# A change to a kernel

A Trainium2 kernel in raw Bass. Each change is traced through the code before it is run; then its result is given, and at the end why.

## The inputs

From the reference program:

~~~python
D_MODEL = 1024
BATCH = 1
SEQ = 1024
DEPTH = 1
DEC_BATCH = 8
DEC_SEQ = 1
PAST_LEN = 8192
PAGE_SIZE = 128
MIX_WIDTH = D_MODEL
SSM_WIDTH = MIX_WIDTH // 2
CONV_WIDTH = MIX_WIDTH - SSM_WIDTH
SSM_GROUP = 16
N_SSM_GROUPS = SSM_WIDTH // SSM_GROUP
SSM_STATE = 64
CONV_K = 3
CONV_HEADS = 8
D_FF = 2816
IN_PROJ_WIDTH = SSM_WIDTH + 3 * CONV_WIDTH
EPS = 1e-6
DT_MIN = 1e-3
DT_MAX = 1e-1
kernel_name = "hymba_s5_shortconv_macaron_step"
~~~

The reference program's inputs, by name, type and shape:

~~~text
x_prompt: float32 [1, 1024, 1024]
x_sample: float32 [8, 1, 1024]
state_ssm_re: float32 [1, 8, 32, 64]
state_ssm_im: float32 [1, 8, 32, 64]
state_conv: float32 [1, 8, 2, 512]
ffn1_norm: float32 [1, 1024]
ffn1_w_gate: float32 [1, 1024, 2816]
ffn1_w_up: float32 [1, 1024, 2816]
ffn1_w_down: float32 [1, 2816, 1024]
mix_norm: float32 [1, 1024]
w_in: float32 [1, 1024, 2048]
ssm_lambda_re: float32 [1, 32, 64]
ssm_lambda_im: float32 [1, 32, 64]
ssm_log_dt: float32 [1, 32]
ssm_b_re: float32 [1, 32, 64, 16]
ssm_b_im: float32 [1, 32, 64, 16]
ssm_c_re: float32 [1, 32, 16, 64]
ssm_c_im: float32 [1, 32, 16, 64]
ssm_d: float32 [1, 512]
ssm_w_glu: float32 [1, 512, 512]
ssm_b_glu: float32 [1, 512]
conv_w: float32 [1, 3, 512]
w_out: float32 [1, 1024, 1024]
ffn2_norm: float32 [1, 1024]
ffn2_w_gate: float32 [1, 1024, 2816]
ffn2_w_up: float32 [1, 1024, 2816]
ffn2_w_down: float32 [1, 2816, 1024]
final_norm: float32 [1024]
~~~

## The kernel

This version passes the check below. Parts that the changes do not touch are left out, as marked.

~~~python
from contextlib import ExitStack
import numpy as np
import concourse.bass as bass
from concourse import mybir
F32 = mybir.dt.float32
F32R = mybir.dt.float32r
ALU = mybir.AluOpType
ACT = mybir.ActivationFunctionType
P = 128
D = 1024
DC = D // P
SEQ = 1024
DEC = 8
S8 = 8
NK = SEQ // S8
NT = SEQ + DEC
TB = 3
TW = NT // TB
QW = TW // 4
NPAIR = TB * DC // 2
XN = TB * DC
FF = 2816
NF = FF // P
W = 512
WC = W // P
# ... lines 26 to 28 left out
NS = 64
# ... lines 30 to 32 left out
YC = DEC + NK
# ... lines 34 to 40 left out
        self.slot, self.before = slot, before
# ... lines 42 to 47 left out
    def weigh(name, slot, times=1):
        weights[name] = (slot, loaded[slot])
        loaded[slot] += times
    def add(name, slot, weighted=False, times=1, weights_in=None):
# ... lines 52 to 59 left out
    for j, slot in enumerate((2, 1, 0, 1)):
# ... lines 61 to 83 left out
UNITS, WEIGHTS = plan()
# ... lines 85 to 91 left out
DOWN1, DOWNC, DOWNS = 0, NF, NF + WC
TILES = TB * DC
# ... lines 94 to 100 left out
PASSES = 2 * PAIRS2
A11, A12, A21, A22, S1, S2, S3, S4 = range(8)
B13, B23, B11, B21, B22, T1, T2, T3, T4 = range(9)
PRODUCTS = {"V1a": (A11, B13, "v", True, False), "V1b": (A12, B23, "v", False, True),
            "M1": (A11, B11, "x", True, True), "M2": (A12, B21, "y", True, True),
            "M6": (S2, T2, "x", True, True), "M5": (S1, T1, "v", True, True),
            "M7": (S3, T3, "x", True, True), "V2a": (A21, B13, "y", True, False),
            "M3": (S4, B22, "v", True, True), "M4": (A22, T4, "x", True, True),
# ... lines 109 to 132 stand in the diff
    q, r = divmod(n, 6)
    return TB - 1 - r // 2, 2 * q + r % 2
TILE_AFTER = [1 + 43 * n // TILES for n in range(TILES)]
def hybrid_trunk(nc, a, o):
    ctx = ExitStack()
    def sb(name, shape, dt=F32, stack=ctx):
        return stack.enter_context(nc.sbuf_tensor(name, shape, dt))
    def sem(name):
        return ctx.enter_context(nc.semaphore(name))
    def dram(name, shape):
        return nc.dram_tensor(name, shape, F32, kind="Internal").ap()
    with ctx:
# ... lines 145 to 153 left out
        RAW = sb("RAW", [P, 3, D])
# ... lines 155 to 158 left out
        S = sb("S", [P, NT])
        T = sb("T", [P, NT])
# ... lines 161 to 175 left out
        XD = sb("XD", [DEC, D], F32, st)
# ... lines 177 to 180 left out
        T2RAW = sb("T2RAW", [P, 4, TW], F32, st)
        sb("over_HH", [P, 2 * NT - 4 * TW], F32, st)
        st2 = ExitStack()
        B12 = sb("B12", [P, 4, TW], F32, st2)
# ... lines 185 to 212 left out
        AST = [sb(f"AST{n}", [P, 512], F32, st) for n in range(2)]
# ... lines 214 to 238 left out
        X = sb("X", [P, S8, D], F32, st)
# ... lines 240 to 263 left out
        UH, UL, UR = [None] * 8, [None] * 8, [None] * 8
# ... lines 265 to 289 left out
        def xh(u):
            return XHM[:, u] if u < 6 else XHX[:, u - 6]
        def xl(u):
            return XLM[:, u] if u < 6 else XLX[:, u - 6]
        def xr(u):
            return XRM[:, u] if u < 6 else XRX[:, u - 6]
# ... lines 296 to 299 left out
        AB = [[PAIRS[0][:, 0:512], PAIRS[0][:, 512:1024], PAIRS[2][:, 0:512]],
              [PAIRS[1][:, 0:512], PAIRS[1][:, 512:1024], PAIRS[2][:, 512:1024]]]
        DB = [ctx.enter_context(nc.psum_tensor(f"bank_down{b}", [P, 512], F32)) for b in range(2)]
# ... lines 303 to 315 left out
        gate_done = sem("gate_done")
# ... lines 317 to 327 left out
        xn_tmp = sem("xn_tmp")
# ... lines 329 to 368 left out
        small_out = sem("small_out")
        st_out = sem("st_out")
        gf_in = sem("gf_in")
# ... lines 372 to 377 stand in the diff
        xu_hi = sem("xu_hi")
        t_made = sem("t_made")
        xu_ready = [sem(f"xu_ready_{u}") for u in range(9)]
        products = sem("products")
        copied = sem("copied")
        summed = sem("summed")
        silu_done = sem("silu_done")
        h_raw = sem("h_raw")
# ... lines 386 to 393 left out
        block = ctx.enter_context(nc.Block())
# ... lines 395 to 400 left out
        BANK = [{"x": AB[g][0], "y": AB[g][1], "v": AB[g][2]} for g in range(2)]
        def gated(block):
            return (S, T)[block[0]][:, cols(block[1])]
# ... lines 404 to 441 left out
        def take(eng, unit, bank=0):
# ... lines 443 to 462 left out
        def _(sp):
            def load(slot, n, src):
                if not (isinstance(n, int) and n == 0):
                    sp.wait_ge(w_split[slot], n)
                dst = RAW[:, slot, :]
                if len(src.shape) == 3:
                    dst = dst.rearrange("p (c m) -> p c m", m=P)[:, 0:src.shape[1]]
# ... lines 470 to 535 left out
            for j in range(WC):
                q = slice(4 * j, 4 * j + 4)
                sp.dma_start(T0[:, q], T0D[:, q]).then_inc(y_tab[j], 16)
                for g2 in range(2):
                    half = slice(g2 * NS, (g2 + 1) * NS)
# ... lines 541 to 568 left out
            for j in range(2, WC):
                load_named(("glu", j))
                load(2, DOWNS + j - 1, down_rows(a["w_out"][0], j - 1))
            load(*WEIGHTS["last_s"], down_rows(a["w_out"][0], 3))
            wide = [a[name][0].rearrange("(c p) m -> p c m", p=P) for name in ("ffn2_w_gate", "ffn2_w_up")]
            def load_unit(t, k):
# ... lines 575 to 612 stand in the diff
                        sp.wait_ge(xn_tmp, 3 * XN)
                    load_quarter(4 * p)
                if t + 2 < PASSES:
                    load_unit(t + 2, A21)
                if g == 0:
                    load_quarter(4 * p + 1)
                    load_quarter(4 * p + 2)
# ... lines 620 to 626 stand in the diff
                sp.wait_ge(out_done, n + 1)
                if s < S8:
                    sp.dma_start(y_rows[:, s, :], OUT[:, n % 4, :]).then_inc(y_out[n % 4], 16)
# ... lines 630 to 634 left out
        def _(pe):
            def product3(out, wh, wl, xh, xl, first, last):
                pe.matmul(out, wh, xh, start=first, stop=False)
                pe.matmul(out, wh, xl, start=False, stop=False)
                return pe.matmul(out, wl, xh, start=False, stop=last)
# ... lines 640 to 643 left out
            def down_tile(d, par, tb, j):
                slot = down_weights(d)[0]
                out, free = down_bank(d, DC * tb + j)
                if isinstance(d, int) and d == 0 and tb == 0 and j < 2:
                    pe.wait_ge(par_free, 3)
                elif isinstance(free, Unit):
                    pe.wait_ge(banks_free[free.slot], free.full(2))
                else:
                    pe.wait_ge(down_free, free)
# ... lines 653 to 663 left out
            def project(unit, weight, xh=XH, xl=XL, k=DC, x_wait=None, down=None):
                slot, number = weight
# ... lines 666 to 683 left out
            def project_two(units, weights, k, after):
                for tb in range(TB):
                    for unit in units:
                        bank_wait(unit, tb)
                    for group in (((0, 1),) if k > 0 and tb < TB - 1 else ((0,), (1,))):
                        if tb == 0:
                            for n in group:
                                slot, number = weights[n]
# ... lines 692 to 704 left out
            def norm_sums(free, k, pairs):
                for m in pairs:
                    tb, n = divmod(m, DC // 2)
                    if n == 0:
                        pe.wait_ge(banks_free[free.slot], free.full(tb))
                    pe.wait_ge(acc_done, NPAIR * (k - 1) + m + 1)
                    for q in range(4):
                        last = pe.matmul(AB[1][tb][0:QW, TW + q:TW + q + 1], pair_of(k, m)[:, q * QW:(q + 1) * QW],
                                         ONES[:, 0:1], start=n == 0 and q == 0, stop=n == DC // 2 - 1 and q == 3)
                    last.then_inc(sums_done, 1)
            def norm_spread(k, tb):
                n = TB * (k - 1) + tb
                pe.wait_ge(rcp_done, n + 1)
                for q in range(4):
                    last = pe.matmul(AB[1][tb][:, q * QW:(q + 1) * QW], RQ[:, n, q:q + 1].broadcast_to([QW, P]),
                                     IDENT[0:QW, 0:QW], start=True, stop=True)
                last.then_inc(spread_full, 1)
            def last_down(d, free, k):
                down_start(d)
                for tb in range(TB):
                    pe.wait_ge(h_ready, 3 * d + tb + 1)
                    for j in range(DC):
                        down_tile(d, d % 2, tb, j)
                        if tb == 1 and j == 0:
                            norm_sums(free, k, (0, 1))
                        if tb == 1 and j == 4:
                            norm_sums(free, k, (2, 3))
                        if tb == 2 and j == 0:
                            norm_spread(k, 0)
# ... lines 734 to 743 stand in the diff
                project_two((ug, uu), (WEIGHTS["gate" + which], FIRST_UP[which]), k, after)
                if between is not None:
                    between()
# ... lines 747 to 756 left out
            def keep_clock(bank, times):
                for n in range(times):
                    pe.transpose(bank[:, (n % 4) * P:(n % 4 + 1) * P], IDENT[:, :], IDENT[:, :])
# ... lines 760 to 771 left out
            def x_spread(s):
                m = P if s < S8 else DEC
                bank, earlier = x_bank(s)
# ... lines 775 to 802 left out
            after = last_down(DOWN1 + NF - 1, UNITS["up1"].at(NF - 1), 1)
# ... lines 804 to 835 left out
            for c in range(WC):
# ... lines 837 to 839 left out
                if c == 0:
                    keep_clock(DB[0], 60)
                    pe.wait_ge(u_in, 16 * 10)
                    for n, items in enumerate(V_BANKS):
                        unit, b = UNITS[("v", n // 3)], n % 3
                        bank_wait(unit, b)
                        for q, i in enumerate(items):
                            ri, g = divmod(i, GP)
                            for g2 in range(2):
                                half = slice(g2 * NS, (g2 + 1) * NS)
# ... lines 850 to 890 left out
            for j in range(WC):
                if j >= 2:
                    pe.wait_ge(down_free, TILES * (DOWNS + j - 2) + 20)
                project(UNITS[("glu", j)], WEIGHTS[("glu", j)], ZH, ZL, WC, x_wait=zw if j == 0 else None)
                if j >= 1:
# ... lines 896 to 905 stand in the diff
                pe.wait_ge(dq_ready, 4 * p + q + 1)
                pe.wait_ge(h_split, len(BLOCKS) * p + 6 - tb)
                at = TILES * p + n
                if at >= 2:
                    pe.wait_ge(pair_free, at - 1)
                hi, lo, _ = quarter(4 * p + q)
                out = DB[at % 2][:, 0:TW]
                for x in range(2):
# ... lines 914 to 970 stand in the diff
                m = NK if s < S8 else DEC
                for c in range(DC):
# ... lines 973 to 975 left out
            for n in range(TILES):
# ... lines 977 to 984 left out
        def _(act):
            def split_hi(slot, n, k=DC, unit=None, down=None):
# ... lines 987 to 991 left out
                act.activation(WH[:, slot, 0:k * P], RAW[:, slot, 0:k * P], ACT.Copy).then_inc(w_hi[slot], 1)
            def h_hi(d, par, tb, wait):
                act.wait_ge(*wait)
                if not (isinstance(d, int) and d < 2):
                    act.wait_ge(down_full, TILES * (d - 1))
                act.activation(HH[:, par, cols(tb)], T[:, cols(tb)], ACT.Copy).then_inc(hi_done, 1)
            def upper(k, i):
                tb, c = divmod(i, DC)
                act.wait_ge(xn_tmp, XN * k + i + 1)
                act.activation(XH[:, c, cols(tb)], ring(i), ACT.Copy).then_inc(xn_hi, 1)
            def spread(n, columns, src):
                act.wait_ge(spread_full, n + 1)
                act.activation(R[:, columns], src, ACT.Copy).then_inc(spread_free, 1)
            def x_upper(i, u):
# ... lines 1006 to 1014 stand in the diff
                    if t == 0:
                        act.wait_ge(gate_done, TB * WC)
# ... lines 1017 to 1025 stand in the diff
                        i = DC * tb + c
                        act.wait_ge(down_free, TILES * d + DC * tb + c + 1)
                        if i >= 6:
# ... lines 1029 to 1043 left out
                if k == 2:
                    act.wait_ge(unit_ready[A21], 1)
                    act.wait_ge(unit_ready[A22], 1)
# ... lines 1047 to 1069 left out
            def ffn(which, down):
                ug, uu = UNITS["gate" + which], UNITS["up" + which]
                wg, wu = GATE[which], UP[which]
                def silu(f, blocks=range(TB)):
                    for tb in blocks:
                        act.wait_ge(banks_full[0], ug.at(f).full(tb))
                        if not (isinstance(f, int) and f == 0):
                            act.wait_ge(banks_free[1], uu.at(f - 1).full(tb))
                        else:
                            take(act, ug, tb)
                            wait_xn(act, 0 if down == 0 else 2)
                        act.activation(S[:, cols(tb)], AB[0][tb][:, 0:TW], ACT.Silu).then_inc(banks_free[0], 1)
# ... lines 1082 to 1117 left out
            def x_rms(s):
                src, m = (X[:, s, :], P) if s < S8 else (XD[:, :], DEC)
# ... lines 1120 to 1162 left out
            def next_split(name):
                i = WEIGHTED.index(name)
                slot, number = WEIGHTS[name]
# ... lines 1166 to 1168 left out
            for j in range(WC):
                unit = UNITS[("u", j)]
                dst = (S, T)[j % 2]
# ... lines 1172 to 1183 left out
            for n in range(12):
# ... lines 1185 to 1190 left out
                else:
                    if n == 8:
                        act.wait_ge(disc_p, 5)
                    src = AB[unit.slot][b][0:32, :].rearrange("p (g n) -> p g n", n=P)
# ... lines 1195 to 1206 left out
            for c in range(WC):
# ... lines 1208 to 1220 left out
                if c == 0:
                    act.wait_ge(xs_zero, 1)
                    for n, items in enumerate(V_BANKS):
# ... lines 1224 to 1226 left out
                        src = AB[vu.slot][b][:, 0:len(items) * YC].rearrange("p (q n) -> p q n", n=YC)
# ... lines 1228 to 1255 left out
            act.activation(VO[:, :], AB[unit.slot][0][0:16, :], ACT.Copy).then_inc(banks_free[unit.slot], 3)
# ... lines 1257 to 1259 left out
            for tb in range(TB):
                for j in range(WC):
# ... lines 1262 to 1264 left out
                    act.activation(ZH[:, j, cols(tb)], ZT[:, j, cols(tb)], ACT.Copy).then_inc(z_hi, 1)
            split_hi(2, DOWNS, down=DOWNS - 1)
            for j in range(WC):
                unit = UNITS[("glu", j)]
                for tb in range(TB):
                    act.wait_ge(banks_full[unit.slot], unit.full(tb))
                    if j > 0:
                        act.wait_ge(gate_done, 3 * (j - 1) + tb + 1)
# ... lines 1273 to 1275 left out
                for tb in range(TB):
                    h_hi(DOWNS + j, j % 2, tb, (gate_done, 3 * j + tb + 1))
                if j < 2:
                    next_split(("glu", j + 2))
                if j == 3:
# ... lines 1281 to 1290 stand in the diff
                act.wait_ge(dq_in[quarter_slot(n)], 16 if n == 4 * PAIRS2 - 1 else 16 * (n // 3 + 1))
                act.activation(quarter(n)[0][:, :], quarter(n)[2][:, :], ACT.Copy).then_inc(dq_hi, 1)
            def silu(t, name, bank, block):
                act.wait_ge(products, products_after(t, name))
                act.activation(gated(block), BANK[0][bank][:, 0:TW], ACT.Silu).then_inc(silu_done, 1)
            def silu_sum(t, name, block):
                act.wait_ge(summed, sum_count(t, name))
                act.activation(gated(block), gated(block), ACT.Silu).then_inc(silu_done, 1)
            def copy_m1(t):
                act.wait_ge(products, products_after(t, "M1"))
                act.activation((gated, hidden)[t % 2]((0, 1)), BANK[t % 2]["x"][:, 0:TW], ACT.Copy).then_inc(copied, 1)
            def h_hi2(p, n):
# ... lines 1303 to 1334 stand in the diff
                    silu_sum(t, "C22", (1, 2))
                    unit_hi(t + 1, S3)
                    unit_hi(t + 1, A21)
                    quarter_hi(4 * p)
# ... lines 1339 to 1346 stand in the diff
                    if p >= 1:
                        act.wait_ge(pair_full, TILES * p)
                    h_hi2(p, 0)
                    copy_m1(t)
# ... lines 1351 to 1382 left out
        def _(dve):
            def f(t):
                return t.bitcast(F32)
# ... lines 1386 to 1414 left out
            def scaled(k, i):
                tb, c = divmod(i, DC)
                if k < 2 and i >= 6:
                    dve.wait_ge(*low_count(k, i - 6))
                dve.scalar_tensor_tensor(ring(i) if k < 2 else x_raw(i), HT[:, c, cols(tb)], GAIN[:, k, c:c + 1], R[:, cols(tb)], ALU.mult,
                                         ALU.mult).then_inc(xn_tmp, 1)
# ... lines 1421 to 1433 left out
            def norm(k, d, scale, splits=()):
# ... lines 1435 to 1461 left out
                def x_lower(i, u):
                    dve.wait_ge(xu_hi, i + 1)
                    dve.tensor_tensor(xl(u)[:, i % 4], x_raw(i), f(xh(u)[:, i % 4]), ALU.subtract).then_inc(xu_ready[u], 1)
                for i in range(3, DC):
# ... lines 1466 to 1472 stand in the diff
                    scaled(k, i)
# ... lines 1474 to 1502 stand in the diff
                def mul(n, tb):
                    if isinstance(n, int) and n == 0:
                        take(dve, uu, tb)
# ... lines 1506 to 1545 left out
            def parameters():
# ... lines 1547 to 1552 left out
                for ri in range(2):
                    dve.wait_ge(par_full, 2 + ri)
                    for g2 in range(2):
                        half = slice(g2 * NS, (g2 + 1) * NS)
                        src = DB[1 - ri][half, :].rearrange("p (g e c) -> p g e c", e=2, c=C16)[:, :, g2, :]
# ... lines 1558 to 1608 left out
            steps = [0]
# ... lines 1610 to 1702 left out
            def unit_lo(t, k):
                if k == A11:
                    dve.wait_ge(s_made, made_count(t, S3))
                if k == A12 or k == S2:
                    dve.wait_ge(s_made, made_count(t, S4))
                if k == S1:
                    dve.wait_ge(s_made, made_count(t, S2))
                dve.wait_ge(u_hi, hi_count(t, k))
                dve.tensor_tensor(UL[k][:, :], UR[k][:, :], f(UH[k][:, :]), ALU.subtract).then_inc(unit_ready[k], 1)
            def quarter_lo(n):
                dve.wait_ge(dq_hi, n + 1)
                hi, lo, raw = quarter(n)
                dve.tensor_tensor(lo[:, :], raw[:, :], f(hi[:, :]), ALU.subtract).then_inc(dq_ready, 1)
            def pair_add(p, n):
                tb, j = tile_of(p, n)
                at = TILES * p + n
                dve.wait_ge(pair_full, at + 1)
                dve.scalar_tensor_tensor(HT[:, j, cols(tb)], DB[at % 2][:, 0:TW], 0.5, HT[:, j, cols(tb)], ALU.mult, ALU.add
                                         ).then_inc(pair_free, 1)
# ... lines 1722 to 1728 stand in the diff
                dve.tensor_tensor(at(dst), BANK[t % 2][bank][:, 0:TW], at(block), ALU.add).then_inc(summed, 1)
            def u2_c11(t):
                combine(t, "U2", "M6", "x", (0, 1), (0, 2))
                combine(t, "C11", "M2", "y", (0, 1), (0, 1))
            def u3_c22_u4(t):
                combine(t, "U3", "M7", "x", (0, 2), (1, 1), "U2")
# ... lines 1735 to 1740 left out
            def mul(t, name, bank, block):
                p = t // 2
                dve.wait_ge(products, products_after(t, name))
                dve.wait_ge(silu_done, silu_count(p, block))
                dve.tensor_tensor(hidden(block), BANK[1][bank][:, 0:TW], gated(block), ALU.mult).then_inc(h_raw, 1)
            def mul_sum(t, name, block):
                p = t // 2
                dve.wait_ge(summed, sum_count(t, name))
                dve.wait_ge(silu_done, silu_count(p, block))
                dve.tensor_tensor(hidden(block), hidden(block), gated(block), ALU.mult).then_inc(h_raw, 1)
            def h_lo2(p, n):
                x, tb = BLOCKS[n]
# ... lines 1753 to 1772 stand in the diff
                        if name == "V2a":
                            unit_lo(t + 1, S1)
                            unit_lo(t + 1, A11)
                        if name == "M3":
                            c12(t)
                            unit_lo(t + 1, S3)
# ... lines 1779 to 1783 left out
                        if name == "V2b":
                            quarter_lo(4 * p + 1)
                    else:
                        if name == "V1b":
                            mul(t, "V1b", "v", (0, 0))
                        if name == "M2":
                            h_lo2(p, 0)
# ... lines 1791 to 1803 stand in the diff
                            h_lo2(p, 2)
                        if name == "M3":
                            c12(t)
                            mul_sum(t, "C12", (0, 2))
                            if more:
                                unit_lo(t + 1, S3)
# ... lines 1810 to 1844 left out
        def _(pool):
# ... lines 1846 to 1894 left out
            for ri, name in enumerate(("ssm_c_re", "ssm_c_im")):
                src = a[name][0].rearrange("(q g) c p -> (g c) q p", q=4)
# ... lines 1897 to 2031 left out
            def advance(dst, src, i, n):
# ... lines 2033 to 2037 left out
                pool.tensor_tensor(t2[:, 0], src[:, halves[1], :], power(i, 2, n, False), ALU.mult).then_inc(pool_step, 1)
# ... lines 2039 to 2055 left out
            for j in range(WC):
                for g2 in range(2):
                    pool.memset(CB[g2 * NS:(g2 + 1) * NS, 4 * j:4 * j + 4, :, 1 - g2, :], 0.0).then_inc(cb_zero, 1)
# ... lines 2059 to 2095 stand in the diff
                pool.wait_ge(xu_hi, i + 1)
                pool.tensor_tensor(xl(u)[:, i % 4], x_raw(i), xh(u)[:, i % 4].bitcast(F32), ALU.subtract
                                   ).then_inc(xu_ready[u], 1)
            for i in range(4, DC):
# ... lines 2100 to 2111 stand in the diff
                unit_lo(t, A22)
                unit_lo(t, S4)
_OUTS = [("y_prompt", (1, SEQ, D)), ("y_sample", (DEC, 1, D)), ("re_prompt", (1, 1, G, NS)), ("im_prompt", (1, 1, G, NS)),
# ... lines 2115 to 2129 left out
~~~

## The check

Each version is built for the chip and then run in the instruction-level simulator with its race detector on. The run must end, and the outputs must be finite and agree with the reference within bounds. A version can fail by a data race, a semaphore race, a deadlock, NaN or inf, wrong values, a read of memory that it has not written, or a refusal by the build. The simulator fills memory that was never written with NaN and refuses most reads of bytes that still belong to an earlier tile.

## Change 1, to the kernel above

~~~diff
--- before.py
+++ after.py
@@ -109,24 +109,38 @@
             "V2b": (A22, B23, "y", False, True)}
 SUMS = ["U2", "C11", "U3", "C22", "U4", "C12", "C21"]
 ORDER = ["V1a", "V1b", "M1", "M2", "M6", "M5", "M7", "V2a", "M3", "M4", "V2b"]
-FIRST_ORDER = ["V1a", "V1b", "V2a", "V2b", "M1", "M2", "M6", "M5", "M7", "M3", "M4"]
+PLAIN = [(0, 0, "v"), (1, 0, "y"), (0, 1, "x"), (1, 1, "v"), (0, 2, "y"), (1, 2, "x")]
+PLAIN_X = [(B13, B23), (B11, B21), (T2, B22)]
+PLAIN_ORDER = [(n + i, half) for n in (0, 2, 4) for half in range(2) for i in range(2)]
 BLOCKS = [(0, 0), (0, 1), (1, 2), (0, 2), (1, 1), (1, 0)]
-FIRST_BLOCKS = [(0, 0), (1, 0), (0, 1), (1, 2), (0, 2), (1, 1)]
+PLAIN_BLOCKS = [block[:2] for block in PLAIN]
 HI_ORDER = [A11, A12, S1, S2, S3, A21, S4, A22]
+PLAIN_HI = [A11, A12, A21, A22]
 MADE_ORDER = [S1, S2, S3, S4]
 OUT_ORDER = [6, 7, 8, 3, 4, 5, 0, 1, 2]
 def products_after(t, name):
-    return len(ORDER) * t + (FIRST_ORDER if t == 0 else ORDER).index(name) + 1
-def unit_used(t, unit):
-    return max(products_after(t, name) for name in ORDER if PRODUCTS[name][0] == unit)
+    return len(PLAIN_ORDER) + len(ORDER) * (t - 1) + ORDER.index(name) + 1
+def plain_after(n):
+    return PLAIN_ORDER.index((n, 1)) + 1
+def slot_used(t, slot):
+    if t == 0:
+        steps = [i + 1 for i, (n, half) in enumerate(PLAIN_ORDER) if slot_of(0, 2 * PLAIN[n][0] + half) == slot]
+        return max(steps) if steps else None
+    return max(products_after(t, name) for name in ORDER if PRODUCTS[name][0] == slot)
 def sum_count(t, name):
-    return len(SUMS) * t + SUMS.index(name) + 1
+    return len(SUMS) * (t - 1) + SUMS.index(name) + 1
 def silu_count(p, block):
-    return len(BLOCKS) * p + (FIRST_BLOCKS if p == 0 else BLOCKS).index(block) + 1
+    return len(BLOCKS) * p + (PLAIN_BLOCKS if p == 0 else BLOCKS).index(block) + 1
+def slot_of(t, unit):
+    return {A11: S3, A12: S4}.get(unit, unit) if t == 0 else unit
+def ready_count(t, unit):
+    return t + 1 if unit in (A21, A22, S3, S4) else t
 def hi_count(t, unit):
-    return len(HI_ORDER) * t + HI_ORDER.index(unit) + 1
+    if t == 0:
+        return PLAIN_HI.index(unit) + 1
+    return len(PLAIN_HI) + len(HI_ORDER) * (t - 1) + HI_ORDER.index(unit) + 1
 def made_count(t, unit):
-    return len(MADE_ORDER) * t + MADE_ORDER.index(unit) + 1
+    return len(MADE_ORDER) * (t - 1) + MADE_ORDER.index(unit) + 1
 def tile_of(p, n):
     if p == PAIRS2 - 1:
         return TB - 1 - n // DC, n % DC
@@ -372,6 +386,7 @@
         out_done = sem("out_done")
         y_out = [sem(f"y_out_{n}") for n in range(4)]
         a_in = [sem(f"a_in_{k}") for k in range(4)]
+        plain_in = [sem(f"plain_in_{k}") for k in range(2)]
         s_made = sem("s_made")
         u_hi = sem("u_hi")
         unit_ready = [sem(f"unit_ready_{k}") for k in range(8)]
@@ -575,38 +590,44 @@
                 p, g = divmod(t, 2)
                 f, first = 2 * p + k // 2, 4 * (k % 2)
                 if k < 2:
-                    dst = UR[k]
-                    if t > 0:
-                        sp.wait_ge(products, unit_used(t - 1, k))
+                    dst = UR[slot_of(t, k)]
+                    if t > 1:
+                        sp.wait_ge(products, slot_used(t - 1, k))
                 else:
                     dst = AST[k - 2]
                     if t > 0:
                         sp.wait_ge(unit_ready[k], t)
+                    if t > 1:
                         sp.wait_ge(s_made, made_count(t - 1, S3 if k == A21 else S1))
                 sp.dma_start(dst[:, :].rearrange("p (c m) -> p c m", m=P), wide[g][:, first:first + 4, f * P:(f + 1) * P]
-                             ).then_inc(a_in[k], 16)
+                             ).then_inc(plain_in[k] if t == 0 and k < 2 else a_in[k], 16)
             def load_quarter(n):
                 p, q = divmod(n, 4)
                 if n == 4 * PAIRS2 - 1:
-                    sp.wait_ge(products, unit_used(PASSES - 1, S2))
+                    sp.wait_ge(products, slot_used(PASSES - 1, S2))
                 elif n >= 3:
                     sp.wait_ge(pair_full, 6 * (n - 2))
                 src = a["ffn2_w_down"][0][2 * p * P:(2 * p + 2) * P, 256 * q:256 * (q + 1)]
                 sp.dma_start(quarter(n)[2][:, :].rearrange("p (f m) -> p f m", f=2), src.rearrange("(f p) m -> p f m", p=P)
                              ).then_inc(dq_in[quarter_slot(n)], 16)
-            for k in (A11, A12, A21, A22):
-                load_unit(0, k)
+            load_unit(0, A21)
+            load_unit(0, A22)
+            load_unit(1, A11)
+            load_unit(1, A12)
             sp.wait_ge(small_out, 16 * 7)
+            sp.wait_ge(gate_done, TB * WC)
+            load_unit(0, A11)
+            load_unit(0, A12)
             sp.wait_ge(sums_done, 2 * NPAIR)
             load_unit(1, A21)
             load_unit(1, A22)
             for t in range(PASSES):
                 p, g = divmod(t, 2)
-                if t + 1 < PASSES:
+                if 1 < t + 1 < PASSES:
                     load_unit(t + 1, A11)
                 if g == 0 and p >= 1:
                     load_quarter(4 * p - 1)
-                if t + 1 < PASSES:
+                if 1 < t + 1 < PASSES:
                     load_unit(t + 1, A12)
                 if g == 0:
                     if p == 0:
@@ -620,7 +641,7 @@
                 if t + 2 < PASSES:
                     load_unit(t + 2, A22)
             load_quarter(4 * PAIRS2 - 1)
-            sp.wait_ge(products, unit_used(PASSES - 1, A12))
+            sp.wait_ge(products, slot_used(PASSES - 1, A12))
             sp.dma_start(GF[:, :], a["final_norm"].rearrange("(o d) -> o d", o=1).to_broadcast([P, D])).then_inc(gf_in, 16)
             y_rows = o["y_prompt"].rearrange("b (k s) d -> (b k) s d", s=S8)
             for n, s in enumerate(OUT_ORDER):
@@ -734,10 +755,12 @@
                             norm_sums(free, k, (4, 5))
                         if tb == 2 and j == 4:
                             norm_sums(free, k, (6, 7))
+                if k == 2:
+                    norm_sums(free, k, (8, 9))
+                    norm_spread(k, 1)
+                    return {}
                 norm_spread(k, 1)
                 norm_sums(free, k, (8, 9))
-                if k == 2:
-                    norm_sums(free, k, (10, 11))
                 return {(0, 1, 0): lambda: norm_sums(free, k, (10, 11)), (0, 1, 7): lambda: norm_spread(k, 2)}
             def ffn(which, down, k, after, between):
                 ug, uu = UNITS["gate" + which], UNITS["up" + which]
@@ -896,10 +919,13 @@
                     down_start(DOWNS + j - 1)
                     for tb in range(TB):
                         down_block(DOWNS + j - 1, (j - 1) % 2, tb)
-            after = last_down(DOWNS + 3, UNITS[("glu", 3)], 2)
+            last_down(DOWNS + 3, UNITS[("glu", 3)], 2)
             pe.wait_ge(down_free, TILES * (DOWNS + WC))
             pe.wait_ge(banks_free[0], UNITS[("glu", 2)].full(2))
             pe.wait_ge(banks_free[1], UNITS[("glu", 3)].full(2))
+            keep_clock(AB[0][0], 12)
+            norm_sums(UNITS[("glu", 3)], 2, (10, 11))
+            keep_clock(AB[0][0], 8)
             def pair_tile(p, n):
                 tb, j = tile_of(p, n)
                 q = j // 2
@@ -914,57 +940,69 @@
                     m = slice(256 * x + (j % 2) * P, 256 * x + (j % 2 + 1) * P)
                     last = product3(out, hi[:, m], lo[:, m], HH[:, x, cols(tb)], HL[:, x, cols(tb)], x == 0, x == 1)
                 last.then_inc(pair_full, 1)
+            for i, (n, half) in enumerate(PLAIN_ORDER):
+                f, tb, bank = PLAIN[n]
+                k, u = slot_of(0, 2 * f + half), PLAIN_X[tb][half]
+                pe.wait_ge(unit_ready[k], 1)
+                if half == 0 and n >= 3:
+                    pe.wait_ge(silu_done, n - 2)
+                for c in range(4):
+                    pe.wait_ge(xu_ready[u], c + 1)
+                    m = slice(c * P, (c + 1) * P)
+                    last = product3(BANK[0][bank][:, 0:TW], UH[k][:, m], UL[k][:, m], xh(u)[:, c], xl(u)[:, c],
+                                    half == 0 and c == 0, half == 1 and c == 3)
+                last.then_inc(products, 1)
+                if i == 1:
+                    norm_spread(2, 2)
             def product_wait(t, name):
                 p, g = divmod(t, 2)
-                if name == "V1a" and t >= 2:
+                if name == "V1a" and t == 2:
+                    pe.wait_ge(silu_done, len(PLAIN))
+                if name == "V1a" and t >= 3:
                     pe.wait_ge(summed, sum_count(t - 2, "C12"))
-                if name == "M1" and t >= 2:
+                if name == "M1" and t >= 3:
                     pe.wait_ge(summed, sum_count(t - 2, "C21"))
-                if name == "M2" and p >= 1:
-                    pe.wait_ge((silu_done, h_raw)[g], silu_count(p - 1, (1, 0)) if g == 0 else 6 * p)
-                if name == "M2" and t == 0:
-                    pe.wait_ge(silu_done, silu_count(0, (1, 0)))
+                if name == "M2" and g == 0 and p >= 2:
+                    pe.wait_ge(silu_done, silu_count(p - 1, (1, 0)))
+                if name == "M2" and g == 1 and p >= 1:
+                    pe.wait_ge(h_raw, 6 * p)
                 if name == "M6":
-                    pe.wait_ge(copied, t + 1)
+                    pe.wait_ge(copied, t)
                 if name == "M5":
                     pe.wait_ge((silu_done, h_raw)[g], silu_count(p, (0, 0)) if g == 0 else 6 * p + 1)
                 if name == "M7":
                     pe.wait_ge(summed, sum_count(t, "U2"))
-                if name == "V2a" and t > 0:
+                if name == "V2a":
                     pe.wait_ge(summed, sum_count(t, "C11"))
                 if name == "M3":
                     pe.wait_ge(summed, sum_count(t, "U4"))
                 if name == "M4":
                     pe.wait_ge(summed, sum_count(t, "U3"))
-            for t in range(PASSES):
+            for t in range(1, PASSES):
                 p, g = divmod(t, 2)
-                for i, name in enumerate(FIRST_ORDER if t == 0 else ORDER):
+                for i, name in enumerate(ORDER):
                     k, u, bank, first, final = PRODUCTS[name]
-                    pe.wait_ge(unit_ready[k], t + 1)
+                    pe.wait_ge(unit_ready[k], ready_count(t, k))
                     product_wait(t, name)
-                    if t == 0 and u >= B22:
-                        pe.wait_ge(xu_ready[u], 1)
+                    if t == 1 and u >= T1:
+                        pe.wait_ge(xu_ready[u], 5 if u == T2 else 1)
                     for c in range(4):
-                        if t == 0 and u < B22:
-                            pe.wait_ge(xu_ready[u], c + 1)
                         m = slice(c * P, (c + 1) * P)
                         last = product3(BANK[g][bank][:, 0:TW], UH[k][:, m], UL[k][:, m], xh(u)[:, c], xl(u)[:, c],
                                         first and c == 0, final and c == 3)
                         if c == 3:
                             last.then_inc(products, 1)
-                        if g == 0 and p >= 1:
+                        if g == 0:
                             for n in range(TILES):
                                 if TILE_AFTER[n] == 4 * i + c:
                                     pair_tile(p - 1, n)
-                    if t == 0 and name == "V1a":
-                        norm_spread(2, 2)
             p = PAIRS2 - 1
             def out_tile(n):
                 s = OUT_ORDER[n]
                 if n == 0:
                     pe.wait_ge(silu_done, 6 * PAIRS2)
                     pe.wait_ge(h_raw, 6 * PAIRS2)
-                    pe.wait_ge(summed, len(SUMS) * PASSES)
+                    pe.wait_ge(summed, len(SUMS) * (PASSES - 1))
                 if n >= 3:
                     pe.wait_ge(out_done, n - 2)
                 pe.wait_ge(pair_free, TILES * p + DC * (n // 3 + 1))
@@ -1006,9 +1044,13 @@
                 act.wait_ge(xn_tmp, 2 * XN + i + 1)
                 act.activation(xh(u)[:, i % 4], x_raw(i), ACT.Copy).then_inc(xu_hi, 1)
             def unit_hi(t, k):
+                slot = slot_of(t, k)
                 if k in (A11, A12):
-                    act.wait_ge(a_in[k], 16 * (t + 1))
-                    src = UR[k]
+                    if t == 0:
+                        act.wait_ge(plain_in[k], 16)
+                    else:
+                        act.wait_ge(a_in[k], 16 * t)
+                    src = UR[slot]
                 elif k in (A21, A22):
                     act.wait_ge(a_in[k], 16 * (t + 1))
                     src = AST[k - 2]
@@ -1017,9 +1059,9 @@
                 else:
                     act.wait_ge(s_made, made_count(t, k))
                     src = UR[k]
-                if t > 0:
-                    act.wait_ge(products, unit_used(t - 1, k))
-                act.activation(UH[k][:, :], src[:, :], ACT.Copy).then_inc(u_hi, 1)
+                if t > 0 and slot_used(t - 1, k) is not None:
+                    act.wait_ge(products, slot_used(t - 1, k))
+                act.activation(UH[slot][:, :], src[:, :], ACT.Copy).then_inc(u_hi, 1)
             def norm(k, d, free_unit):
                 def squares(tb, first, last):
                     for c in range(first, last):
@@ -1281,10 +1323,7 @@
                     split_hi(*WEIGHTS["last_s"], unit=UNITS[("glu", 3)])
                 if 1 <= j < WC - 1:
                     split_hi(2, DOWNS + j, down=DOWNS + j - 1)
-                if j == 2:
-                    for k in (A11, A12, S1, S2):
-                        unit_hi(0, k)
-            for k in (S3, A21, S4, A22):
+            for k in PLAIN_HI:
                 unit_hi(0, k)
             norm(2, DOWNS + 3, [UNITS[("glu", 3)]])
             def quarter_hi(n):
@@ -1303,32 +1342,48 @@
                 x, tb = BLOCKS[n]
                 act.wait_ge(h_raw, 6 * p + n + 1)
                 act.activation(HH[:, x, cols(tb)], hidden(BLOCKS[n]), ACT.Copy).then_inc(h_high, 1)
+            def silu_plain(n):
+                f, tb, bank = PLAIN[n]
+                act.wait_ge(products, plain_after(n))
+                act.activation(gated((f, tb)), BANK[0][bank][:, 0:TW], ACT.Silu).then_inc(silu_done, 1)
+            def x_unit_hi(u, made):
+                act.wait_ge(t_made, made)
+                act.activation(xh(u), T2RAW[:, :, :] if u == T2 else xr(u), ACT.Copy).then_inc(xu_hi, 1)
             act.wait_ge(sums_done, 2 * NPAIR)
-            silu(0, "V1b", "v", (0, 0))
-            silu(0, "V2b", "y", (1, 0))
-            act.wait_ge(t_made, 1)
-            act.activation(xh(T1), xr(T1), ACT.Copy).then_inc(xu_hi, 1)
-            copy_m1(0)
+            silu_plain(0)
+            silu_plain(1)
+            for i in range(2 * DC, 2 * DC + 4):
+                x_upper(i, T2)
             for i in range(2 * DC + 4, XN):
                 x_upper(i, B22)
-            act.wait_ge(t_made, 2)
-            act.activation(xh(T2), T2RAW[:, :, :], ACT.Copy).then_inc(xu_hi, 1)
-            act.wait_ge(t_made, 3)
-            act.activation(xh(T3), xr(T3), ACT.Copy).then_inc(xu_hi, 1)
-            act.wait_ge(t_made, 4)
-            act.activation(xh(T4), xr(T4), ACT.Copy).then_inc(xu_hi, 1)
-            for t in range(PASSES):
+            silu_plain(2)
+            silu_plain(3)
+            x_unit_hi(T1, 2)
+            x_unit_hi(T4, 3)
+            unit_hi(1, A11)
+            unit_hi(1, A12)
+            unit_hi(1, S1)
+            x_unit_hi(T3, 4)
+            silu_plain(4)
+            unit_hi(1, S2)
+            unit_hi(1, S3)
+            silu_plain(5)
+            x_unit_hi(T2, 4)
+            unit_hi(1, A21)
+            quarter_hi(0)
+            unit_hi(1, S4)
+            unit_hi(1, A22)
+            quarter_hi(1)
+            for t in range(1, PASSES):
                 p, g = divmod(t, 2)
                 more = t + 1 < PASSES
                 if g == 0:
-                    if t > 0:
-                        act.wait_ge(h_raw, 6 * p)
-                        silu(t, "V1b", "v", (0, 0))
-                        copy_m1(t)
+                    act.wait_ge(h_raw, 6 * p)
+                    silu(t, "V1b", "v", (0, 0))
+                    copy_m1(t)
                     silu_sum(t, "C11", (0, 1))
                     unit_hi(t + 1, A11)
-                    if p >= 1:
-                        quarter_hi(4 * p - 1)
+                    quarter_hi(4 * p - 1)
                     unit_hi(t + 1, A12)
                     unit_hi(t + 1, S1)
                     unit_hi(t + 1, S2)
@@ -1339,8 +1394,7 @@
                     silu_sum(t, "C12", (0, 2))
                     silu_sum(t, "C21", (1, 1))
                     unit_hi(t + 1, S4)
-                    if t > 0:
-                        silu(t, "V2b", "y", (1, 0))
+                    silu(t, "V2b", "y", (1, 0))
                     unit_hi(t + 1, A22)
                     quarter_hi(4 * p + 1)
                 else:
@@ -1466,7 +1520,7 @@
                     scaled(k, i)
                     if i < 7:
                         x_lower(i - 3, B13)
-                    if i == 6:
+                    if i == 5:
                         reciprocal(2)
                 dve.wait_ge(spread_free, S8 + 1 + TB * (k - 1) + 2)
                 for i in range(DC, 2 * DC):
@@ -1474,29 +1528,24 @@
                     if DC + 1 <= i < DC + 5:
                         x_lower(i - 1, B11)
                 dve.wait_ge(spread_free, S8 + 1 + TB * (k - 1) + 3)
-                for i in range(2 * DC, 2 * DC + 4):
+                for i in range(2 * DC, XN):
                     scaled(k, i)
-                dve.wait_ge(xn_tmp, 2 * XN + 2 * DC + 4)
+                    if 2 * DC + 1 <= i < 2 * DC + 5:
+                        x_lower(i - 1, T2)
+                dve.wait_ge(xn_tmp, 3 * XN)
                 dve.wait_ge(xu_ready[B11], 4)
                 dve.tensor_tensor(xr(T1), B12[:, :, :], xr(T1), ALU.subtract).then_inc(t_made, 1)
-                for i in range(2 * DC + 4, XN):
-                    scaled(k, i)
-                dve.wait_ge(xn_tmp, 3 * XN)
                 dve.wait_ge(t_made, 1)
                 dve.tensor_tensor(T2RAW[:, :, :], xr(T3), xr(T1), ALU.subtract).then_inc(t_made, 1)
-                dve.wait_ge(xu_hi, 2 * DC + 1 + 4)
-                dve.tensor_tensor(xl(B22), xr(T3), f(xh(B22)), ALU.subtract).then_inc(xu_ready[B22], 1)
-                dve.wait_ge(xu_hi, 2 * DC + 1 + 5)
-                dve.tensor_tensor(xl(T2), T2RAW[:, :, :], f(xh(T2)), ALU.subtract).then_inc(xu_ready[T2], 1)
-                dve.wait_ge(xu_ready[B22], 1)
                 dve.wait_ge(t_made, 2)
-                dve.tensor_tensor(xr(T3), xr(T3), B12[:, :, :], ALU.subtract).then_inc(t_made, 1)
                 dve.wait_ge(xu_ready[B21], 4)
                 dve.tensor_tensor(xr(T4), xr(T4), T2RAW[:, :, :], ALU.subtract).then_inc(t_made, 1)
-                dve.wait_ge(xu_hi, 2 * DC + 1 + 6)
-                dve.tensor_tensor(xl(T3), xr(T3), f(xh(T3)), ALU.subtract).then_inc(xu_ready[T3], 1)
-                dve.wait_ge(xu_hi, 2 * DC + 1 + 7)
-                dve.tensor_tensor(xl(T4), xr(T4), f(xh(T4)), ALU.subtract).then_inc(xu_ready[T4], 1)
+                dve.wait_ge(xu_ready[B22], 4)
+                dve.tensor_tensor(xr(T3), xr(T3), B12[:, :, :], ALU.subtract).then_inc(t_made, 1)
+            def x_unit_lo(u, number):
+                dve.wait_ge(xu_hi, XN + number)
+                dve.tensor_tensor(xl(u), T2RAW[:, :, :] if u == T2 else xr(u), f(xh(u)), ALU.subtract
+                                  ).then_inc(xu_ready[u], 1)
             def ffn(which, down):
                 ug, uu = UNITS["gate" + which], UNITS["up" + which]
                 wg, wu = GATE[which], UP[which]
@@ -1722,7 +1771,7 @@
             def combine(t, name, product, bank, block, dst, after=None):
                 dve.wait_ge(products, products_after(t, product))
                 if after is None:
-                    dve.wait_ge(copied, t + 1)
+                    dve.wait_ge(copied, t)
                 else:
                     dve.wait_ge(summed, sum_count(t, after))
                 at = (gated, hidden)[t % 2]
@@ -1753,20 +1802,29 @@
                 dve.wait_ge(h_high, 6 * p + n + 1)
                 dve.tensor_tensor(HL[:, x, cols(tb)], hidden(BLOCKS[n]), f(HH[:, x, cols(tb)]), ALU.subtract
                                   ).then_inc(h_split, 1)
-            for t in range(PASSES):
+            x_unit_lo(T4, 2)
+            unit_lo(1, S1)
+            x_unit_lo(T3, 3)
+            unit_lo(1, S2)
+            unit_lo(1, A11)
+            unit_lo(1, S3)
+            x_unit_lo(T2, 4)
+            unit_lo(1, A12)
+            quarter_lo(0)
+            quarter_lo(1)
+            for t in range(1, PASSES):
                 p, g = divmod(t, 2)
                 more = t + 1 < PASSES
                 if g == 1 and p >= 1:
                     dve.wait_ge(pair_full, TILES * p)
                 for i, name in enumerate(ORDER):
                     if g == 0:
-                        if p >= 1:
-                            for n in range(TILES):
-                                if 4 * i <= TILE_AFTER[n] < 4 * i + 4:
-                                    pair_add(p - 1, n)
+                        for n in range(TILES):
+                            if 4 * i <= TILE_AFTER[n] < 4 * i + 4:
+                                pair_add(p - 1, n)
                         if name == "M6":
                             u2_c11(t)
-                        if name == "M5" and p >= 1:
+                        if name == "M5":
                             quarter_lo(4 * p - 1)
                         if name == "M7":
                             u3_c22_u4(t)
@@ -1791,13 +1849,12 @@
                         if name == "M6":
                             u2_c11(t)
                             mul_sum(t, "C11", (0, 1))
-                        if name == "M5":
-                            quarter_lo(4 * p + 2)
-                            h_lo2(p, 1)
                         if name == "M7":
                             u3_c22_u4(t)
                             mul_sum(t, "C22", (1, 2))
                         if name == "V2a":
+                            quarter_lo(4 * p + 2)
+                            h_lo2(p, 1)
                             if more:
                                 unit_lo(t + 1, S1)
                                 unit_lo(t + 1, A11)
@@ -2059,37 +2116,31 @@
             pool.wait_ge(cb_zero, 2 * WC)
             pool.wait_ge(conv_step, 10 * WC)
             def make(t, k):
-                if t > 0:
-                    pool.wait_ge(products, unit_used(t - 1, k))
+                if slot_used(t - 1, k) is not None:
+                    pool.wait_ge(products, slot_used(t - 1, k))
                 if k == S1:
                     pool.wait_ge(a_in[A21], 16 * (t + 1))
                     pool.wait_ge(a_in[A22], 16 * (t + 1))
                     ins = pool.tensor_tensor(UR[S1][:, :], AST[0][:, :], AST[1][:, :], ALU.add)
                 elif k == S2:
-                    pool.wait_ge(a_in[A11], 16 * (t + 1))
+                    pool.wait_ge(a_in[A11], 16 * t)
                     pool.wait_ge(s_made, made_count(t, S1))
                     ins = pool.tensor_tensor(UR[S2][:, :], UR[S1][:, :], UR[A11][:, :], ALU.subtract)
                 elif k == S3:
                     ins = pool.tensor_tensor(UR[S3][:, :], UR[A11][:, :], AST[0][:, :], ALU.subtract)
                 else:
-                    pool.wait_ge(a_in[A12], 16 * (t + 1))
+                    pool.wait_ge(a_in[A12], 16 * t)
                     pool.wait_ge(s_made, made_count(t, S2))
                     ins = pool.tensor_tensor(UR[S4][:, :], UR[A12][:, :], UR[S2][:, :], ALU.subtract)
                 ins.then_inc(s_made, 1)
             def unit_lo(t, k):
                 pool.wait_ge(u_hi, hi_count(t, k))
-                raw = AST[k - 2] if k in (A21, A22) else UR[k]
-                pool.tensor_tensor(UL[k][:, :], raw[:, :], UH[k][:, :].bitcast(F32), ALU.subtract).then_inc(unit_ready[k], 1)
-            make(0, S1)
-            make(0, S2)
-            unit_lo(0, S1)
+                slot = slot_of(t, k)
+                raw = AST[k - 2] if k in (A21, A22) else UR[slot]
+                pool.tensor_tensor(UL[slot][:, :], raw[:, :], UH[slot][:, :].bitcast(F32), ALU.subtract
+                                   ).then_inc(unit_ready[slot], 1)
             pool.wait_ge(gate_done, TB * WC)
-            make(0, S3)
-            unit_lo(0, A21)
-            make(0, S4)
-            unit_lo(0, A22)
-            pool.wait_ge(s_made, made_count(0, S4))
-            for k in (A11, A12, S2, S3, S4):
+            for k in PLAIN_HI:
                 unit_lo(0, k)
             norm(2)
             def x_lower(i, u):
@@ -2100,12 +2151,16 @@
                 x_lower(i, B23)
             for i in range(DC + 4, 2 * DC):
                 x_lower(i, B21)
-            pool.wait_ge(xu_hi, 2 * DC + 1)
-            pool.wait_ge(t_made, 2)
+            make(1, S1)
+            make(1, S2)
+            for i in range(2 * DC + 4, XN):
+                x_lower(i, B22)
+            pool.wait_ge(xu_hi, XN + 1)
             pool.tensor_tensor(xl(T1), xr(T1), xh(T1).bitcast(F32), ALU.subtract).then_inc(xu_ready[T1], 1)
             for t in range(1, PASSES):
-                make(t, S1)
-                make(t, S2)
+                if t > 1:
+                    make(t, S1)
+                    make(t, S2)
                 make(t, S3)
                 unit_lo(t, A21)
                 make(t, S4)
~~~

### Trace

1. The hunks in order.
   - Tables: `FIRST_ORDER` goes. `PLAIN`, `PLAIN_ORDER`, `slot_of`, `slot_used` and `ready_count` come. The counts of `products`, `summed`, `u_hi` and `s_made` are rebased.
   - New semaphores `plain_in`.
   - SP: pass 1 A11/A12 load before pass 0, and pass 0 goes to UR[S3]/UR[S4] after `gate_done`.
   - PE: `norm_sums` and `norm_spread` for k=2 reordered, with `keep_clock` on AB[0][0]. Twelve plain steps use BANK[0], and the fast loop starts at t=1.
   - ACT: `unit_hi` slots, `silu_plain`, and a new sequence before the loop.
   - DVE: `reciprocal(2)` earlier, B12 parts in slot T2, T4 made before T3, later split work moved.
   - Pool: plain lows, then `make(1, S1)`, `make(1, S2)` and the B22 lows.

2. Do the new counters agree?
   - `PLAIN_ORDER` is (0,0),(1,0),(0,1),(1,1),(2,0),(3,0),(2,1),(3,1),(4,0),(5,0),(4,1),(5,1).
   - `plain_after` gives 3,4,7,8,11,12.
   - `slot_used(0, ·)` is 9 for S3, 11 for S4, 10 for A21, 12 for A22, and None for A11, A12, S1, S2.
   - `products` is 12 after the plain part, and V1a of t=1 is 13. `summed` at t=1 starts at 1.
   - `u_hi` is 4 after `PLAIN_HI`. The ACT text for pass 1 runs A11, A12, S1, S2, S3, A21, S4, A22, giving 5 to 12 as `hi_count` says.
   - `s_made` runs 1 to 4. `copied` is t. These agree.

3. Are the raw loads safe?
   - `load_unit(1, A11)` fills UR[A11] and raises `a_in[0]` to 16. Its users wait `16 * t` = 16. Pass 2 raises it to 32.
   - `load_unit(0, A11)` fills UR[S3] and raises `plain_in[0]`, on which ACT waits 16.
   - The former writer of UR[S3] was Pool after `gate_done` 12. SP now waits the same 12 and `small_out` 112. What earlier Pool buffers lie under UR[S3] is left out, so nothing more can be derived there.
   - `make(1, S3)` rewrites UR[S3] after `products` 9, which needed `unit_ready[S3]` and so the low's read.
   - UR[A11] is reloaded for t=2 after M1 of t=1. DVE's low for A11 waited `s_made` 3, so both Pool readers are done.

4. AST. `load_unit(1, A21)` waits `sums_done` 24 and `unit_ready[A21]` 1. No pass 0 `make` reads AST any more, so dropping the `s_made` wait at t=1 loses nothing. At t=2 the waits are `unit_ready` 2 and `s_made` 3 or 1, covering the pass 1 readers.

5. PSUM of the plain steps.
   - Blocks 0 to 5 use banks v, y, x, v, y, x. Block 3 waits `silu_done` 1, block 4 waits 2, block 5 waits 3: each is the copy-out of the previous holder.
   - Two groups interleave in different banks, so a start in one does not clear the other's bits. The Trainium skill's PSUM page limits the clearing to one bank.
   - `keep_clock(AB[0][0])` follows `banks_free[0]` at full(2). `norm_sums` (10,11) stays in AB[1][2], another bank.
   - V1a of t=1 reaches AB[1][2] after the plain steps saw `xu_ready[T2]` and `xu_ready[B22]`, which follow `spread_free` of the third spread.
   - V1a of t=2 waits `silu_done` 6, covering v, x and y. M2 at t=3 waits `h_raw` 6.

6. The T2 slot holds B12 first.
   - ACT writes parts 16 to 19, taking `xu_hi` to 20. DVE's `x_lower(16..19, T2)` wait 17 to 20 and bring `xu_ready[T2]` to 4. Steps (4,0) and (5,0) wait up to 4.
   - Could the real T2 overwrite them early? ACT issues `x_unit_hi(T2, 4)` after `silu_plain(5)`, which waited `products` 12. DVE's low waits `xu_hi` 28.
   - M6 of t=1 waits `xu_ready[T2]` 5. No old value can satisfy that wait.

7. The derived inputs.
   - B22 highs make `xu_hi` 24, then T1 25, T4 26, T3 27, T2 28. Pool waits 25, and DVE's `number` values 2, 3, 4 give 26, 27, 28.
   - `t_made` is T1=1, T2=2, T4=3, T3=4, and the highs wait 2, 3, 4, 4.
   - T3 in place over B22 waits `xu_ready[B22]` 4, and the T2 read of it ended at `t_made` 2. T4 over B21 waits `xu_ready[B21]` 4.
   - T2RAW with `over_HH` spans 2*NT, apparently HH. The first HH write, `h_hi2(0, 0)`, waits `h_raw`, which DVE raises after `x_unit_lo(T2, 4)`.

8. Does anything wait in a circle at the start?
   - PE steps 0 and 1 need `xu_ready[B13]`, then the third spread. `reciprocal(2)` at i=5 needs `sums_done` 24, whose last pairs now wait for `down_free`; no visible down work depends on the scaled values.
   - DVE's T2 lows need ACT past `silu_plain(1)`, `products` 4, from B13 and B23, already given by DVE and Pool.
   - Pool's `make(1, S1)` needs `a_in[A21]` 32, which follows `sums_done` 24. Then the B22 lows run, then T1.
   - ACT's `unit_hi(1, S3)` needs `s_made` 3. Pool reaches it after T1's low and `products` 9.
   - DVE's A12 low needs `s_made` 4. Pool first does `unit_lo(1, A21)`, needing `u_hi` 10, which ACT issues before `quarter_hi(0)`.
   - `quarter_hi(1)` needs SP past `load_unit(2, A21)`, that is `unit_ready[A21]` 2 and `s_made` 3. Both come.

9. `norm_sums` (8,9) now precedes `norm_spread(2, 1)`. Could ACT want the second spread before making those squares? ACT's norm lines 1047 to 1069 are left out, so the printed lines neither close nor show a cycle.

10. Moved splits at t odd. `h_lo2(p, 1)` reads hidden (0,1) after `u3_c22_u4`. The printed U3 destination is (1,1), and the outputs C22 and C12 are multiplied at (1,2) and (0,2), so (0,1) appears unhurt. The remaining combine lines are left out. The PE waits for `dq_ready` and `h_split` come only in the next even pass, or for the last pair after the loop.

11. The values. PLAIN_X pairs (B13,B23), (B11,B21) and (B12 in T2,B22) with row halves 0 to 3 and 4 to 7 of both weight columns, matching `first = 4 * (k % 2)`. Silu results land in `gated((f, tb))`, and `silu_count(0, ·)` indexes `PLAIN_BLOCKS`: (0,1) gives 3, the third silu. C11 of t=1 multiplies it correctly.

12. Weighing. No certain fault appears. The remaining risks are unseen overlays (the earlier first write to `xh(T2)` and `xl(T2)`, the DMA into UR[S3]) and the sum/spread order of step 9. The riskiest printed access is the rewriting of `xh(T2)`, closed by `act.wait_ge(products, plain_after(n))` with n=5. The forecast is a pass.

Verdict before the run: it passes the check (chance of passing: 72 in 100).

### Result

The version passed the check. It also gave the right result on a Trainium2 chip.

## Why change 1 passed

A near version failed with a semaphore race:

~~~text
SemaphoreRace: Activation (I-11964) waits for semaphore $199 a_in_0 >= 16, which can be met by SP (I-266) (incremented it to 16) and also by SP (I-270) (incremented it to 32): on hardware the wait may pass after either.
~~~

From that version to this one:

~~~diff
--- before.py
+++ after.py
@@ -387,4 +387,5 @@
         y_out = [sem(f"y_out_{n}") for n in range(4)]
         a_in = [sem(f"a_in_{k}") for k in range(4)]
+        plain_in = [sem(f"plain_in_{k}") for k in range(2)]
         s_made = sem("s_made")
         u_hi = sem("u_hi")
@@ -600,5 +601,5 @@
                         sp.wait_ge(s_made, made_count(t - 1, S3 if k == A21 else S1))
                 sp.dma_start(dst[:, :].rearrange("p (c m) -> p c m", m=P), wide[g][:, first:first + 4, f * P:(f + 1) * P]
-                             ).then_inc(a_in[k], 16)
+                             ).then_inc(plain_in[k] if t == 0 and k < 2 else a_in[k], 16)
             def load_quarter(n):
                 p, q = divmod(n, 4)
@@ -1046,5 +1047,8 @@
                 slot = slot_of(t, k)
                 if k in (A11, A12):
-                    act.wait_ge(a_in[k], 16 * (t + 1))
+                    if t == 0:
+                        act.wait_ge(plain_in[k], 16)
+                    else:
+                        act.wait_ge(a_in[k], 16 * t)
                     src = UR[slot]
                 elif k in (A21, A22):
@@ -2120,5 +2124,5 @@
                     ins = pool.tensor_tensor(UR[S1][:, :], AST[0][:, :], AST[1][:, :], ALU.add)
                 elif k == S2:
-                    pool.wait_ge(a_in[A11], 16 * (t + 1))
+                    pool.wait_ge(a_in[A11], 16 * t)
                     pool.wait_ge(s_made, made_count(t, S1))
                     ins = pool.tensor_tensor(UR[S2][:, :], UR[S1][:, :], UR[A11][:, :], ALU.subtract)
@@ -2126,5 +2130,5 @@
                     ins = pool.tensor_tensor(UR[S3][:, :], UR[A11][:, :], AST[0][:, :], ALU.subtract)
                 else:
-                    pool.wait_ge(a_in[A12], 16 * (t + 1))
+                    pool.wait_ge(a_in[A12], 16 * t)
                     pool.wait_ge(s_made, made_count(t, S2))
                     ins = pool.tensor_tensor(UR[S4][:, :], UR[A12][:, :], UR[S2][:, :], ALU.subtract)
~~~

The easiest place to break was the reversed load order. SP now issues `load_unit(1, A11)` into UR[A11] before `load_unit(0, A11)` into UR[S3].

In the near version both loads incremented `a_in[0]`: the pass 1 load to 16, the pass 0 load to 32. Activation waited `16 * (t + 1)` = 16 for pass 0, so the other pass's load could satisfy it. The message reports this: `a_in_0 >= 16` can be met by I-266 (to 16) and also by I-270 (to 32). These are likely the pass 1 and pass 0 A11 loads. Passing after I-266 alone would let Activation copy UR[S3] before its bytes land. That outcome on a chip was not run.

In this version `.then_inc(plain_in[k] if t == 0 and k < 2 else a_in[k], 16)` gives the pass 0 loads their own counter. `act.wait_ge(plain_in[k], 16)` then has one possible incrementer. `a_in[0]` reaches 16 only through pass 1, matching `16 * t` in `unit_hi` and in `make` for S2. The later load goes to pass 2 and waits for `slot_used(1, k)`.

The deciding rule is behind the message: for loads counted by one semaphore, an increment that a wait does not count must be ordered after the wait or after the increments that the wait counts. The Trainium skill's DMA page agrees, asking for one semaphore per in-flight slot.

The trace in hindsight. The forecast was right. Step 3 decided it: `load_unit(1, A11)` raises `a_in[0]` to 16, its users wait 16, and the pass 0 load raises `plain_in[0]` instead. It states these counts but never asks what a shared counter would do, and step 12 ranks the rewriting of `xh(T2)` as riskiest.

Step 8's `sums_done` 24 for `reciprocal(2)` rests on left-out lines. Steps 3 and 9 left the earlier overlay of UR[S3] and the `norm_spread(2, 1)` order open, and step 10 left the remaining combine lines open. The simulator pass and the correct chip result show no failure from these in those runs.

To carry over. When loads counted by one semaphore are reissued in a different order from their pass numbers, check that each wait value names the load whose bytes are read, and that every increment it does not count is ordered after the wait or after the increments it counts.
